# Down-projection product pipeline handled two expert chunks at a time: paired activation scratch, loads, gating, high and low parts

A Trainium2 kernel in raw Bass, reviewed for correctness before it was run.

## The reference

~~~python
import math
import jax, jax.numpy as jnp
from jax import lax
import numpy as np
D_MODEL = 1024
BATCH = 1
SEQ = 512
DEPTH = 1
DEC_BATCH = 8
DEC_SEQ = 4
PAST_LEN = 4096
PAGE_SIZE = 128
N_HEADS_A = 4
D_A = D_MODEL
HEAD_DIM = D_A // N_HEADS_A
CHUNK = 64
D_B = D_MODEL
CONV_WIDTH = 3
N_KEYS = 128
N_EXPERTS = N_KEYS * N_KEYS
N_RHEADS = 8
D_KEY = 256
D_HALF = D_KEY // 2
TOPK = 16
TOKEN_BLOCK = 128
EPS = 1e-6
IN_COLS = 4 * D_A + 2 * N_HEADS_A + 3 * D_B + 2 * D_MODEL
kernel_name = "hybrid_mlstm_shortconv_peer_step"
def _split_points():
    sizes = (D_A, D_A, D_A, D_A, N_HEADS_A, N_HEADS_A, D_B, D_B, D_B, D_MODEL, D_MODEL)
    return tuple(np.cumsum(sizes)[:-1].tolist())
def rmsnorm(x, g):
    x32 = x.astype(jnp.float32)
    y = x32 * lax.rsqrt(jnp.mean(x32 * x32, axis=-1, keepdims=True) + EPS)
    return (y * g.astype(jnp.float32)).astype(x.dtype)
def mlstm_chunkwise(q, k, v, i_pre, logf, c0, n0, m0):
    b, s, h, d = q.shape
    L = math.gcd(s, CHUNK)
    nc = s // L
    def chunks_vec(t):
        return t.astype(jnp.float32).reshape(b, nc, L, h, d).transpose(1, 0, 3, 2, 4)
    def chunks_gate(t):
        return t.reshape(b, nc, L, h).transpose(1, 0, 3, 2)
    causal = jnp.tril(jnp.ones((L, L), dtype=bool))
    def step(carry, xs):
        c, n, m = carry
        qc, kc, vc, ic, fc = xs
        bcum = jnp.cumsum(fc, axis=-1)
        dmat = bcum[..., :, None] - bcum[..., None, :] + ic[..., None, :]
        dmat = jnp.where(causal, dmat, -jnp.inf)
        inter = bcum + m[..., None]
        m_row = jnp.maximum(inter, jnp.max(dmat, axis=-1))
        w = jnp.exp(dmat - m_row[..., None])
        a = jnp.exp(inter - m_row)
        sw = jnp.einsum('bhtd,bhsd->bhts', qc, kc) * w
        num = a[..., None] * jnp.einsum('bhvk,bhtk->bhtv', c, qc) + jnp.einsum('bhts,bhsv->bhtv', sw, vc)
        den = a * jnp.einsum('bhk,bhtk->bht', n, qc) + jnp.sum(sw, axis=-1)
        hout = num / jnp.maximum(jnp.abs(den), jnp.exp(-m_row))[..., None]
        m_new = m_row[..., -1]
        decay = jnp.exp(bcum[..., -1:] - bcum + ic - m_new[..., None])
        a_end = jnp.exp(bcum[..., -1] + m - m_new)
        c_new = a_end[..., None, None] * c + jnp.einsum('bhs,bhsv,bhsk->bhvk', decay, vc, kc)
        n_new = a_end[..., None] * n + jnp.einsum('bhs,bhsk->bhk', decay, kc)
        return (c_new, n_new, m_new), hout
    carry0 = (c0.astype(jnp.float32), n0.astype(jnp.float32), m0.astype(jnp.float32))
    xs = (chunks_vec(q), chunks_vec(k), chunks_vec(v), chunks_gate(i_pre), chunks_gate(logf))
    (c1, n1, m1), hs = lax.scan(step, carry0, xs)
    hs = hs.transpose(1, 0, 3, 2, 4).reshape(b, s, h, d)
    return hs, c1, n1, m1
def short_conv(u, buf, w):
    s = u.shape[1]
    ext = jnp.concatenate([buf.astype(u.dtype), u], axis=1)
    y = ext[:, 0:s] * w[0]
    for j in range(1, CONV_WIDTH):
        y = y + ext[:, j:j + s] * w[j]
    return y, ext[:, s:]
def hybrid_mixer(h, c0, n0, m0, buf0, w_in, b_if, head_norm, w_out_a, w_out_b, conv_w, w_o):
    bsz, s, _ = h.shape
    proj = jnp.einsum('bsd,dc->bsc', h, w_in)
    q, k, v, o, ig, fg, cb, cc, cx, ga, gb = jnp.split(proj, _split_points(), axis=-1)
    def heads(t):
        return t.reshape(bsz, s, N_HEADS_A, HEAD_DIM)
    i_pre = (ig + b_if[:N_HEADS_A]).astype(jnp.float32)
    logf = jax.nn.log_sigmoid((fg + b_if[N_HEADS_A:]).astype(jnp.float32))
    hcell, c1, n1, m1 = mlstm_chunkwise(heads(q), heads(k) * (HEAD_DIM ** -0.5), heads(v), i_pre, logf, c0, n0, m0)
    hn = hcell * lax.rsqrt(jnp.mean(hcell * hcell, axis=-1, keepdims=True) + EPS) * head_norm.astype(jnp.float32)
    ha = (jax.nn.sigmoid(heads(o).astype(jnp.float32)) * hn).astype(h.dtype).reshape(bsz, s, D_A)
    ya = jnp.einsum('bsc,cd->bsd', ha, w_out_a)
    conv_y, buf1 = short_conv(cc * cx, buf0, conv_w)
    yb = jnp.einsum('bsc,cd->bsd', cb * conv_y, w_out_b)
    merged = jax.nn.sigmoid(ga) * ya + jax.nn.sigmoid(gb) * yb
    out = jnp.einsum('bsd,de->bse', merged, w_o)
    return out, c1, n1, m1, buf1
def peer(h, w_query, keys1, keys2, expert_u, expert_v):
    shp = h.shape
    t = h.reshape(-1, D_MODEL)
    n_tok = t.shape[0]
    pad = (-n_tok) % TOKEN_BLOCK
    t = jnp.pad(t, ((0, pad), (0, 0)))
    blocks = t.reshape(-1, TOKEN_BLOCK, D_MODEL)
    def block_fn(xb):
        qb = jnp.einsum('td,dc->tc', xb, w_query).reshape(TOKEN_BLOCK, N_RHEADS, 2, D_HALF)
        s1 = jnp.einsum('thd,hkd->thk', qb[:, :, 0], keys1).astype(jnp.float32)
        s2 = jnp.einsum('thd,hkd->thk', qb[:, :, 1], keys2).astype(jnp.float32)
        v1, i1 = lax.top_k(s1, TOPK)
        v2, i2 = lax.top_k(s2, TOPK)
        cand = (v1[..., :, None] + v2[..., None, :]).reshape(TOKEN_BLOCK, N_RHEADS, TOPK * TOPK)
        cand_idx = (i1[..., :, None] * N_KEYS + i2[..., None, :]).reshape(TOKEN_BLOCK, N_RHEADS, TOPK * TOPK)
        best, pos = lax.top_k(cand, TOPK)
        idx = jnp.take_along_axis(cand_idx, pos, axis=-1)
        gate = jax.nn.softmax(best, axis=-1)
        u = expert_u[idx]
        act = jax.nn.gelu(jnp.einsum('thkd,td->thk', u, xb).astype(jnp.float32), approximate=False)
        vv = expert_v[idx]
        return jnp.einsum('thk,thkd->td', (gate * act).astype(xb.dtype), vv)
    out = lax.map(block_fn, blocks).reshape(-1, D_MODEL)[:n_tok]
    return out.reshape(shp)
def setup_inputs(seed: int = 0) -> dict:
    key = jax.random.key(seed)
    ks = jax.random.split(key, 24)
    f32 = jnp.float32
    nrm = lambda k, shp, sc: jax.random.normal(k, shp, f32) * sc
    return {
        "x_prompt": nrm(ks[0], (BATCH, SEQ, D_MODEL), 1.0),
        "x_sample": nrm(ks[1], (DEC_BATCH, DEC_SEQ, D_MODEL), 1.0),
        "state_mlstm_C": nrm(ks[2], (DEPTH, DEC_BATCH, N_HEADS_A, HEAD_DIM, HEAD_DIM), HEAD_DIM ** -0.5),
        "state_mlstm_n": nrm(ks[3], (DEPTH, DEC_BATCH, N_HEADS_A, HEAD_DIM), 0.1),
        "state_mlstm_m": nrm(ks[4], (DEPTH, DEC_BATCH, N_HEADS_A), 1.0),
        "state_conv": nrm(ks[5], (DEPTH, DEC_BATCH, CONV_WIDTH - 1, D_B), 1.0),
        "norm_mix": 1.0 + nrm(ks[6], (DEPTH, D_MODEL), 0.05),
        "w_in": nrm(ks[7], (DEPTH, D_MODEL, IN_COLS), D_MODEL ** -0.5),
        "b_if": jnp.concatenate([nrm(ks[8], (DEPTH, N_HEADS_A), 0.1),
                                 3.0 + nrm(ks[9], (DEPTH, N_HEADS_A), 0.5)], axis=-1),
        "head_norm": 1.0 + nrm(ks[10], (DEPTH, N_HEADS_A, HEAD_DIM), 0.05),
        "w_out_a": nrm(ks[11], (DEPTH, D_A, D_MODEL), D_A ** -0.5),
        "w_out_b": nrm(ks[12], (DEPTH, D_B, D_MODEL), D_B ** -0.5),
        "conv_w": nrm(ks[13], (DEPTH, CONV_WIDTH, D_B), CONV_WIDTH ** -0.5),
        "w_o": nrm(ks[14], (DEPTH, D_MODEL, D_MODEL), D_MODEL ** -0.5),
        "norm_ffn": 1.0 + nrm(ks[15], (DEPTH, D_MODEL), 0.05),
        "w_query": nrm(ks[16], (DEPTH, D_MODEL, N_RHEADS * D_KEY), D_MODEL ** -0.5),
        "sub_keys1": nrm(ks[17], (DEPTH, N_RHEADS, N_KEYS, D_HALF), D_HALF ** -0.5),
        "sub_keys2": nrm(ks[18], (DEPTH, N_RHEADS, N_KEYS, D_HALF), D_HALF ** -0.5),
        "expert_u": nrm(ks[19], (DEPTH, N_EXPERTS, D_MODEL), D_MODEL ** -0.5),
        "expert_v": nrm(ks[20], (DEPTH, N_EXPERTS, D_MODEL), N_RHEADS ** -0.5),
        "norm_final": 1.0 + nrm(ks[21], (D_MODEL,), 0.05),
    }
def reference(x_prompt, x_sample, state_mlstm_C, state_mlstm_n, state_mlstm_m, state_conv,
              norm_mix, w_in, b_if, head_norm, w_out_a, w_out_b, conv_w, w_o,
              norm_ffn, w_query, sub_keys1, sub_keys2, expert_u, expert_v, norm_final):
    xp, xs = x_prompt, x_sample
    cp_l, np_l, mp_l, bp_l = [], [], [], []
    cs_l, ns_l, ms_l, bs_l = [], [], [], []
    for l in range(DEPTH):
        mix_w = (w_in[l], b_if[l], head_norm[l], w_out_a[l], w_out_b[l], conv_w[l], w_o[l])
        hp = rmsnorm(xp, norm_mix[l])
        yp, cp, np_, mp, bp = hybrid_mixer(
            hp,
            jnp.zeros((BATCH, N_HEADS_A, HEAD_DIM, HEAD_DIM), jnp.float32),
            jnp.zeros((BATCH, N_HEADS_A, HEAD_DIM), jnp.float32),
            jnp.zeros((BATCH, N_HEADS_A), jnp.float32),
            jnp.zeros((BATCH, CONV_WIDTH - 1, D_B), hp.dtype),
            *mix_w)
        xp = xp + yp
        hs = rmsnorm(xs, norm_mix[l])
        ys, cs, ns, ms, bs = hybrid_mixer(hs, state_mlstm_C[l], state_mlstm_n[l], state_mlstm_m[l],
                                          state_conv[l], *mix_w)
        xs = xs + ys
        peer_w = (w_query[l], sub_keys1[l], sub_keys2[l], expert_u[l], expert_v[l])
        xp = xp + peer(rmsnorm(xp, norm_ffn[l]), *peer_w)
        xs = xs + peer(rmsnorm(xs, norm_ffn[l]), *peer_w)
        cp_l.append(cp.astype(state_mlstm_C.dtype)); np_l.append(np_.astype(state_mlstm_n.dtype))
        mp_l.append(mp.astype(state_mlstm_m.dtype)); bp_l.append(bp.astype(state_conv.dtype))
        cs_l.append(cs.astype(state_mlstm_C.dtype)); ns_l.append(ns.astype(state_mlstm_n.dtype))
        ms_l.append(ms.astype(state_mlstm_m.dtype)); bs_l.append(bs.astype(state_conv.dtype))
    y_prompt = rmsnorm(xp, norm_final)
    y_sample = rmsnorm(xs, norm_final)
    c_p = jnp.stack(cp_l, 0)
    n_p = jnp.stack(np_l, 0)
    m_p = jnp.stack(mp_l, 0)
    conv_p = jnp.stack(bp_l, 0)
    c_s = jnp.stack(cs_l, 0)
    n_s = jnp.stack(ns_l, 0)
    m_s = jnp.stack(ms_l, 0)
    conv_s = jnp.stack(bs_l, 0)
    return (y_prompt, y_sample, c_p, n_p, m_p, conv_p, c_s, n_s, m_s, conv_s)
_drawn_inputs = setup_inputs
def setup_inputs(seed=0):
    import zlib
    import numpy as np
    out = dict(_drawn_inputs(seed))
    spreads = {}
    factors = {}
    for name, (base, spread) in spreads.items():
        noise = np.random.default_rng([zlib.crc32(name.encode()), seed]).standard_normal(out[name].shape)
        drawn = base * np.exp(spread * noise) if base else spread * noise
        out[name] = __import__('jax').numpy.asarray(drawn.astype(out[name].dtype))
    for name, factor in factors.items():
        out[name] = (out[name] * factor).astype(out[name].dtype)
    return out
~~~

## The kernel before

This version passed the check below.

Parts that the change does not touch are left out, as marked.

~~~python
from contextlib import ExitStack
import concourse.bass as bass
from concourse import mybir
F32 = mybir.dt.float32
F32R = mybir.dt.float32r
BF16 = mybir.dt.bfloat16
U32 = mybir.dt.uint32
ALU = mybir.AluOpType
ACT = mybir.ActivationFunctionType
AX_X = mybir.AxisListType.X
P = 128
D = 1024
KT = D // P
SEQ = 512
NSEQ, DSEQ = 8, 4
NSAM = NSEQ * DSEQ
NTOK = SEQ + NSAM
HALF = NTOK // 2
H = 4
DH = D // H
HT = DH // P
SB = SEQ // P
NB = SB + 1
RH = 8
NKEY = 128
TOPK = 16
EPS = 1e-6
NEG = -3.0e38
CHUNKS = NKEY
RING = 4
T_Q, T_K, T_V, T_GB, T_GA, T_CONV = (KT * n for n in range(6))
T_WB, T_O, T_WA, T_WO, T_WQ = (T_CONV + KT * n for n in range(3, 8))
T_U = T_WQ + 2 * RH
T_VV = T_U + CHUNKS
T_END = T_VV + CHUNKS
AHEAD = RING - 1
NG = 128
NX = 32
ND = NTOK - NG - NX
B_START = (0, P, 2 * P, ND + NX, ND)
B_SIZE = (P, P, P, NG, NX)
B_GATHER, B_EXTRA = 3, 4
B_DENSE = (0, 1, 2)
ROUTED = (B_GATHER,) + B_DENSE + (B_EXTRA,)
SLOTS = RH * TOPK
FOLD = P // NX
XSLOTS = SLOTS // FOLD
DOTS = SLOTS + XSLOTS
FETCHES = 2 * DOTS
AREA = 64
CAND = AREA + 4 * (TOPK - 4)
UNIT = 4
GROUPS = 12
GTOK = ND // GROUPS
UPG = GTOK // UNIT
PAIR = 2 * UNIT
PAIRS = ND // PAIR
U1 = 44
SPAN = 5
T_L = T_U + U1
SPREAD_TILES = (3, 10, 18, 26, 34)
EXP_TILES = (6, 13, 21, 29, 37)
TURN_TILES = (17, 25, 33)
ROUTE_DOTS = 4
FETCH_TILES = (9, 17, 25, 33)
GRING = 4
ARING = 2
GSET = 8
OH = 3
BANKS_FREED = (4, 5, 6, 7, 1, 3, 0, 2)
UNITS_PER_TILE = 2
# ... lines 72 to 77 left out
def rows_of():
    n, out, last = ROUTE_DOTS * len(FETCH_TILES), {}, None
    for t in range(U1 - AHEAD, CHUNKS - 1):
        if last is not None and t < last + 3:
            continue
        m = 1 if t % 4 == 0 else 2
# ... lines 84 to 90 left out
OUTS = {
# ... lines 92 to 95 left out
def build(nc, x, urows, vrows, wtiles, wgate, keysT, c0T, n0T, m0, conv0, vecs, bif, outs):
    ctx = ExitStack()
    with ctx:
        def sem(name):
            return ctx.enter_context(nc.semaphore(name))
        A = KT * NTOK * 4
# ... lines 102 to 123 left out
        G_MIX, G_HEAD, G_CONV, G_FFN, G_FINAL = 0, 1, 2, 5, 6
# ... lines 125 to 138 left out
        R = [R0 + k * A for k in range(8)]
        T0 = R0 + 8 * A
        TSIZE = nc.sbuf_usable_end - T0
# ... lines 142 to 146 left out
        X = act_buf("x_in", 0)
        H_hi, H_lo = act_buf("h_hi", 1, F32R), act_buf("h_lo", 2, F32R)
        Q, K = act_buf("q", 3), act_buf("k", 4)
        VT = act_buf("v_feature", 0)
        HN = act_buf("hn", 0)
# ... lines 152 to 157 left out
        SG = put("sg", [P, 2 * KT, 2, HALF], F32, R[5])
# ... lines 159 to 171 left out
        GB = R[5]
# ... lines 173 to 175 left out
        W = [put(f"w_sc{n}", [P, SB * SEQ - P * (SB * (SB - 1) // 2)], F32, T0 + 4352 + n * 5120)
# ... lines 177 to 181 left out
        STR = 4
        c0_ring = [put(f"c0_ring{n}", [P, HT, DH], F32, L0 + n * 2048) for n in range(STR)]
        cn_ring = [put(f"cn_ring{n}", [P, HT, DH], F32, T0 + 4352 + 5248 + n * 2048) for n in range(STR)]
        assert 4352 + 5248 + STR * 2048 <= TSIZE and 2 * D * 4 + STR * 2048 <= A
        km = [put(f"km{n}", [3 * NSAM, DH], F32R, T0 + n * 1024) for n in range(2)]
        k3 = put("k3", [3 * NSAM, D], F32R, R[4])
# ... lines 188 to 190 left out
        ROWS = [slice(n * NSAM, (n + 1) * NSAM) for n in range(3)]
# ... lines 192 to 216 left out
        ind = [put(f"ind{b}", [P, 2 * RH, TOPK], U32, E0 + 46080 + b * 1024) for b in range(NB)]
        G_st = [put(f"g_st{n}", [P, NKEY, GTOK], F32, E0 + n * NKEY * GTOK * 4) for n in range(2)]
        e0 = E0 + 51200
        spare = E0 + 2 * NKEY * GTOK * 4
        erow = [put(f"erow{n}", [P, D], F32, e0 + n * 4096) for n in range(GRING)]
        e0 += GRING * 4096
        h_tok = put("h_tok", [P, D], F32, e0)
        y_tok = put("y_tok", [P, D], F32, e0)
        e0 += 4096
        A_ring = [put(f"a_ring{n}", [P, ND], F32, e0 + n * ND * 4) for n in range(ARING)]
        e0 += ARING * ND * 4
        ht_x = put("ht_x", [P, KT, P], F32, e0)
        i21T = put("i21T", [P, 2, ND], F32, e0)
        gT = put("gT", [P, ND], F32, e0 + 2 * ND * 4)
        e0 += 3 * ND * 4
        h_x = put("h_x", [P, D], F32, e0)
        y_x = put("y_x", [P, D], F32, e0)
        e0 += 4096
        oh_at = (e0, e0 + 8192, spare)
        O2A1 = [put(f"o2a1_{n}", [P, 2, PAIR, NKEY], F32, oh_at[n]) for n in range(OH)]
        O2 = [t[:, 0, :, :] for t in O2A1]
        A1 = [t[:, 1, :, :] for t in O2A1]
        P_lo = [put(f"p_lo{n}", [P, ND], F32R, e0 + n * ND * 4) for n in range(4)]
        ht_g = put("ht_g", [P, KT, NG], F32, R[6] + 8192)
        t1 = e0
        small = {}
        for name, dt in (("indf", F32), ("best", F32), ("pos", U32), ("p2", U32), ("p4", U32), ("p3", U32), ("p12", U32),
                         ("m12", F32), ("e1_0", F32), ("e2_0", F32), ("gate_0", F32),
                         ("e1_1", F32), ("e2_1", F32), ("gate_1", F32), ("zsum", F32)):
            n = 2 * RH if name == "indf" else RH
            small[name] = put(name, [P, n, TOPK if name != "zsum" else 1], dt, t1)
            t1 += n * TOPK * 4
        assert t1 <= e0 + 16384 and spare + 16384 <= E0 + 51200 and R[6] + 8192 + KT * NG * 4 <= R[3] + 51200 + GRING * 4096
        e0 += 16384
        row_idx = put("row_idx", [P, SLOTS], U32, e0)
        row_gate = put("row_gate", [P, SLOTS], F32, e0 + 512)
        row_act = put("row_act", [P, SLOTS], F32, e0 + 1024)
        e0 += 1536
        x_idx = put("x_idx", [P, XSLOTS], U32, e0)
        x_gate = put("x_gate", [P, XSLOTS], F32, e0 + 128)
        x_act = put("x_act", [P, XSLOTS], F32, e0 + 256)
        unfold = put("unfold", [P, NX], F32, e0 + 384)
        place16 = put("place16", [P, TOPK, TOPK], BF16, e0 + 512)
        assert e0 + 1024 <= nc.sbuf_usable_end, (e0 + 1024, nc.sbuf_usable_end)
        first, last = GROUPS % 2, (GROUPS - 1) % 2
        pa_at = E0 + first * NKEY * GTOK * 4
        PA = [put(f"pa{n}", [P, ND], F32, pa_at + n * ND * 4) for n in range(4)]
        PG = [put(f"pg{n}", [P, GROUPS, GSET * GTOK], F32, (E0 + last * NKEY * GTOK * 4, spare)[n]) for n in range(2)]
        P_hi = [put(f"p_hi{n}", [P, ND], F32R, pa_at + (4 + n) * ND * 4) for n in range(4)]
        assert 8 * ND <= NKEY * GTOK and GSET * ND <= NKEY * GTOK and spare + GSET * ND * 4 <= E0 + 51200
        assert TSIZE >= 15 * 1024, TSIZE
        A_dram = nc.dram_tensor("a_scratch", (CHUNKS, P, ND), F32).ap()
        G_dram = nc.dram_tensor("g_scratch", (GROUPS, P, NKEY, GTOK), F32).ap()
        pair = [ctx.enter_context(nc.psum_tensor(f"pair{n}", [P, 1024], F32)) for n in range(4)]
        pv = [t[:, :].rearrange("p (a b) -> p a b", a=2)[:, :, 0:HALF] for t in pair]
        def bank(n):
            return pair[n // 2][:, 512 * (n % 2):512 * (n % 2) + 512]
        x_in = [sem(f"x_loaded{k}") for k in range(KT)]
        vec_in, consts_in = sem("vec_loaded"), sem("consts_loaded")
        xh_made, xl_made, rs_made = sem("xh_made"), sem("xl_made"), sem("rs_made")
        wg_in = sem("gate_weights_loaded")
        raw_in = [sem(f"raw_loaded{r}") for r in range(RING)]
        hi_made = sem("weights_hi_made")
        lo_made = sem("weights_lo_made")
# ... lines 281 to 313 left out
        keys_in = sem("keys_loaded")
        sc_done, sc_used = sem("scores_done"), sem("scores_used")
        ind_made, ind_spread = sem("sub_indices_made"), sem("sub_indices_spread")
        sm_arg, sm_exp, choice_made = sem("softmax_arg"), sem("softmax_exp"), sem("choice_made")
        ct_done, ct_used = sem("choice_turned"), sem("choice_kept")
        htok_done, idx_made = sem("h_turned"), sem("row_indices_made")
        rows_in = [sem(f"rows_in{n}") for n in range(GRING)]
        rows_used, row_gelu = sem("rows_used"), sem("row_gelu")
        onehot_made, onehot_gated = sem("onehot_made"), sem("onehot_gated")
        g_done, g_used = sem("gate_units_done"), sem("gate_units_used")
        g_stored = [sem(f"g_stored{n}") for n in range(2)]
        a_stored = [sem(f"a_stored{n}") for n in range(ARING)]
        pa_in = [sem(f"pa_in{n}") for n in range(4)]
        pg_in = [sem(f"pg_in{n}") for n in range(2)]
        p_made, p_hi_made, p_lo_made = sem("p_made"), sem("p_hi_made"), sem("p_lo_made")
        down_done, y_used, yt_done = sem("down_done"), sem("y_used"), sem("y_turned")
        y_made, stored = sem("y_made"), sem("stored")
        def wait_lo(eng, t):
            if t < T_L:
                eng.wait_ge(lo_made, t + 1)
            else:
                eng.wait_ge(lo2_made, t - T_L + 1)
        block = ctx.enter_context(nc.Block())
        @block.sync
        def _(sp):
# ... lines 339 to 379 left out
            load_tiles((T_CONV + RING) // RING, (T_WA + RING) // RING)
            sp.wait_ge(out_used, T_WA + 2)
            sp.dma_start(flat(X_again), x).then_inc(xa_in, 16)
            load_tiles((T_WA + RING) // RING, (T_WO + RING) // RING)
            sp.wait_ge(t_lo, KT * 3)
            sp.dma_start(keys_sb[:, :, :], keysT).then_inc(keys_in, 16)
            load_tiles((T_WO + RING) // RING, (T_L + RING) // RING)
            def load_late(t):
                wait_lo(sp, t - RING)
                sp.dma_start(w_raw[t % RING][:, :, :], wtiles[t]).then_inc(raw_in[t % RING], 16)
            for t in range(T_L + RING, T_VV):
                load_late(t)
            def load_a(c):
                sp.wait_ge(a_stored[c % ARING], 16 * (c // ARING + 1))
                sp.dma_start(PA[c % 4][:, :], A_dram[c]).then_inc(pa_in[c % 4], 16)
            def load_g(k):
                sp.dma_start(PG[k % 2][:, :, :],
                             G_dram[:, :, GSET * k:GSET * (k + 1), :].rearrange("g p c t -> p g (c t)")).then_inc(pg_in[k % 2], 16)
            sp.wait_ge(g_stored[first], 16 * (GROUPS // 2))
            for c in range(4):
                load_a(c)
                load_late(T_VV + c)
                if c == 0:
                    sp.wait_ge(g_stored[last], 16 * ((GROUPS + 1) // 2))
                    load_g(0)
            load_g(1)
            for c in range(4, CHUNKS):
                load_late(T_VV + c)
                sp.wait_ge(p_lo_made, c - 3)
                load_a(c)
                if c % GSET == GSET - 1 and c + 1 < CHUNKS:
                    sp.wait_ge(p_made, c + 1 - GSET)
                    load_g(c // GSET + 1)
            n_out = 0
            for name, src, ready, count in (
                ("o_np", np_sb[:, :], n_used, H), ("o_mp", mp_sb[:, :], rows_made, 1),
                ("o_ms", ms_sb[:, :], rows_made, 1), ("o_ns", ns_sb[:, :, :], sam_hn, 1),
                ("o_convp", convp_sb[:, :, :], t_lo, KT), ("o_convs", convs_sb[:, :, :, :], t_lo, KT),
            ):
                sp.wait_ge(ready, count)
                sp.dma_start(outs[name], src).then_inc(stored, 16)
                n_out += 1
            for n, k in enumerate(BANKS_FREED):
                sp.wait_ge(y_made, n + 1)
                sp.dma_start(outs["o_y"][:, k, :], X2[:, k, :, :].rearrange("p a b -> p (a b)")).then_inc(stored, 16)
# ... lines 425 to 430 left out
        def _(pool):
# ... lines 432 to 465 left out
            def fetch(n):
# ... lines 467 to 472 left out
                pool.indirect_dma_start(out=erow[n % GRING][:, :], out_offset=None, in_=table[:, :],
                                        in_offset=bass.IndirectOffsetOnAxis(ap=column, axis=0)
                                        ).then_inc(rows_in[n % GRING], 16)
            for t in range(U1):
# ... lines 477 to 486 left out
        def _(pe):
            def project(i, t, hi, lo, before=None, after=None):
# ... lines 489 to 491 left out
                for k in range(KT):
                    if before is not None:
                        before(k)
                    for w, xs in ((w_hi, (hi, lo)), (w_lo, (hi,))):
                        for x_part in xs:
                            for a in range(2):
                                mm = nc.tensor.matmul(out[:, 512 * a:512 * a + HALF], w[r][:, k, :],
                                                      x_part[:, k, a, :], start=(k == 0 and w is w_hi and x_part is hi),
                                                      stop=(k == KT - 1 and w is w_lo))
                    if k == KT - 1:
                        mm.then_inc(tile_done, 1)
                    if after is not None:
                        after(k)
            def project_all(t0, n, hi, lo, ready=None):
                if ready is not None:
                    for r in range(RING):
                        project(0, t0 + r, hi, lo, before=lambda k: r == 0 and pe.wait_ge(ready[0], ready[1] + k + 1))
                with pe.Fori(0 if ready is None else 1, n // RING) as i:
                    for r in range(RING):
# ... lines 511 to 524 left out
            for k in range(KT):
                pe.wait_ge(hl_made, k + 1)
                for w, xs in ((wg_hi, (H_hi, H_lo)), (wg_lo, (H_hi,))):
                    for x_part in xs:
                        for a in range(2):
                            mm = nc.tensor.matmul(pair[3][:, 512 * a:512 * a + HALF], w[:, k, :], x_part[:, k, a, :],
                                                  start=(k == 0 and w is wg_hi and x_part is H_hi),
                                                  stop=(k == KT - 1 and w is wg_lo))
            mm.then_inc(gate_done, 1)
            project_all(T_K, KT, H_hi, H_lo)
# ... lines 535 to 638 left out
            for h in range(H):
                for v in range(HT):
                    nc.tensor.matmul(bank(5)[:, (h * HT + v) * NSAM:(h * HT + v + 1) * NSAM],
                                     v_sam[0:NSAM, h * DH + v * P:h * DH + (v + 1) * P], Ws[:, h, :],
                                     start=(h == 0 and v == 0), stop=False, skip_group_check=True)
            pe.sem_inc(upd_done, 2)
            pe.wait_ge(sam_al, 1)
# ... lines 646 to 662 left out
            with pe.Fori(0, H) as i:
                for r in range(RING):
                    def after(k):
                        u, rest = divmod(k + 1, KT // UNITS_PER_TILE)
                        if rest == 0:
                            state_unit(i, UNITS_PER_TILE * r + u - 1)
# ... lines 669 to 697 left out
            for r in range(RING):
                project(0, T_WQ + r, H_hi, H_lo, before=lambda k: r == 0 and pe.wait_ge(hl_made, KT + k + 1))
                if r:
                    scores(0, r - 1)
# ... lines 702 to 725 left out
            def turn_choice(m):
# ... lines 727 to 733 left out
                mm.then_inc(ct_done, 1)
            for c in range(CHUNKS):
                t = T_U + c
                r, out, two = t % RING, pair[t % 2], pair_of(c)
                wait_lo(pe, t)
                pe.wait_ge(out_used, t + 1)
                for k in range(KT):
                    for w, x_part in ((w_hi, H_hi), (w_hi, H_lo), (w_lo, H_hi)):
                        mm = nc.tensor.matmul(out[:, 0:ND], w[r][:, k, :], flat(x_part)[:, k, 0:ND],
                                              start=(k == 0 and w is w_hi and x_part is H_hi),
                                              stop=(k == KT - 1 and w is w_lo))
                    if k == KT - 1:
                        mm.then_inc(tile_done, 1)
                    if two is not None and k % 4 == 3:
                        gate_unit(2 * two + k // 4)
                if c in TURN_TILES:
                    turn_choice(TURN_TILES.index(c))
            pe.wait_ge(g_used, GROUPS * UPG)
            pe.wait_ge(ct_used, 1 + len(B_DENSE))
            for c in range(CHUNKS):
                r, s = (T_VV + c) % RING, c % 4
                wait_lo(pe, T_VV + c)
                pe.wait_ge(p_lo_made, c + 1)
                for n, d in enumerate(BANKS_FREED):
                    if c == 0 and d in (0, 2):
                        pe.wait_ge(out_used, T_VV + 1 + d // 2)
                    for w, x_part in ((w_hi, P_hi), (w_hi, P_lo), (w_lo, P_hi)):
                        mm = nc.tensor.matmul(bank(d)[:, 0:ND], w[r][:, d, :], x_part[s][:, :],
                                              start=(c == 0 and w is w_hi and x_part is P_hi),
                                              stop=(c == CHUNKS - 1 and w is w_lo))
                    if c == CHUNKS - 1 or n == KT - 1:
                        mm.then_inc(down_done, 1)
                    if c == CHUNKS - 1 and n == KT // 2 - 1:
                        pe.wait_ge(y_used, 2)
                        pe.wait_ge(rows_used, FETCHES)
                        for j, k in enumerate((4, 5, 6, 7, 0, 1, 2, 3)):
                            mm = nc.tensor.transpose(bank(4 + j // 4)[:, (j % 4) * NG:(j % 4 + 1) * NG],
                                                     y_tok[0:NG, k * P:(k + 1) * P], ident[0:NG, 0:NG])
                            if j % 4 == 3:
                                mm.then_inc(yt_done, 1)
# ... lines 774 to 781 left out
        def _(act):
# ... lines 783 to 787 left out
            def weights_hi(i, t):
                r = t % RING
                act.wait_ge(raw_in[r], i * 16 + 16 * (t // RING + 1))
                if t >= RING or not isinstance(i, int):
                    act.wait_ge(tile_done, i * RING + (t - RING + 1))
                nc.scalar.activation(w_hi[r][:, :, :], w_raw[r][:, :, :], ACT.Copy).then_inc(hi_made, 1)
            def tile_phase(t0, n, step):
                with act.Fori(0, n // RING) as i:
# ... lines 796 to 810 left out
            def high_parts(base, ks=range(KT)):
                for k in ks:
                    act.wait_ge(ht_made, base + k + 1)
                    if base:
                        tokens = ht[k % 2][:, :, :].rearrange("p a b -> p (a b)")
                        nc.scalar.activation(ht_g[:, k, :], tokens[:, ND + NX:NTOK], ACT.Copy)
                        nc.scalar.activation(ht_x[:, k, :].rearrange("p (s t) -> p s t", s=FOLD),
                                             tokens[:, ND:ND + NX].unsqueeze(1).broadcast_to([P, FOLD, NX]), ACT.Copy)
                    nc.scalar.activation(H_hi[:, k, :, :], ht[k % 2][:, :, :], ACT.Copy).then_inc(hh_made, 1)
            act.wait_ge(vec_in, 16)
            for k in range(KT):
                act.wait_ge(x_in[k], 16)
                nc.scalar.activation(XG_hi[:, k, :, :], X[:, k, :, :], ACT.Copy,
                                     scale=vec[:, G_MIX, k:k + 1]).then_inc(xh_made, 1)
                if k == KT // 2:
# ... lines 826 to 831 left out
            for t in range(T_Q, T_K):
                weights_hi(0, t + AHEAD)
                high_parts(0, range(3 * (t - 1), min(KT, 3 * t)) if t else ())
                if t == 4:
                    act.wait_ge(wg_in, 16)
                    nc.scalar.activation(wg_hi[:, :, :], wg_raw[:, :, :], ACT.Copy).then_inc(wg_hi_made, 1)
            for t in range(T_K, T_V):
                weights_hi(0, t + AHEAD)
# ... lines 840 to 844 left out
                wait_tile(0, t)
                nc.scalar.activation(K[:, t - T_K, :, :], pv[t % 2], ACT.Copy, scale=float(DH) ** -0.5).then_inc(out_used, 1)
                if t == T_K + 3:
                    act.wait_ge(row_args, 3)
# ... lines 849 to 854 left out
            for n in range(2 * NB):
                b, q = divmod(n, 2)
                rows = P if b < SB else NSAM
                act.wait_ge(tr_done, 2 * n + 1)
                dst = K_tok[:, b, :] if b < SB else k_sam[0:NSAM, :]
                nc.scalar.activation(dst[:, q * 512:(q + 1) * 512], bank(4 + (2 * n) % 4)[0:rows, :],
                                     ACT.Copy).then_inc(tr_k_used, 1)
            def decays(h):
                w_off = 0
# ... lines 864 to 870 left out
            for h in range(H):
# ... lines 872 to 886 left out
                nc.scalar.activation(C_out[:, :, :], bank(4).rearrange("p (k v) -> p k v", k=HT),
                                     ACT.Copy).then_inc(cout_made, 1)
                act.wait_ge(cout_made, h + 1)
                act.dma_start(outs["o_cp"][h], C_out[:, :, :]).then_inc(cout_stored, 16)
# ... lines 891 to 895 left out
            nc.scalar.activation(alpha_s[:, :, :], bank(1)[:, 0:P].rearrange("p (h t) -> p h t", h=H),
                                 ACT.Copy).then_inc(sam_al, 1)
            for rows in ROWS[0:2]:
                nc.scalar.activation(k3[rows, :], k_sam[0:NSAM, :], ACT.Copy).then_inc(kv_hi, 1)
            act.wait_ge(sam_arg, 1)
            nc.scalar.activation(Ws[:, :, :], Ws[:, :, :], ACT.Exp, scale=-1.0).then_inc(sam_exp, 1)
            act.wait_ge(vd_made, 1)
            for rows in ROWS[0:3:2]:
                nc.scalar.activation(v3[rows, :], vd[:, :], ACT.Copy).then_inc(kv_hi, 1)
            def step_sigmoid(i, t0, r):
                wait_tile(i, t0 + r)
# ... lines 907 to 917 left out
            with act.Fori(0, 2) as i:
                for m in range(4):
                    for q in range(3):
                        t = 3 * m + q
                        weights_hi(3 * i, T_CONV + t + AHEAD)
                        if q == 0:
                            wait_tile(3 * i, T_CONV + t)
                            act.wait_ge(cc_used, i * 4 + (m + 1))
                            nc.scalar.activation(cc_t[:, :, :], pv[t % 2], ACT.Copy).then_inc(out_used, 1)
                        if q == 2:
                            act.wait_ge(t_made, i * 4 + (m + 1))
                            nc.scalar.activation(S_hi[:, i * 4 + m, :, :], tmp[m % 2][:, :, :],
                                                 ACT.Copy).then_inc(t_hi, 1)
            tile_phase(T_WB, KT, lambda i, t0, r: None)
            act.wait_ge(t_lo, KT)
            def step_o(i, t0, r):
                wait_tile(i, t0 + r)
                nc.scalar.activation(so_t[r % 2][:, :, :], pv[r % 2], ACT.Sigmoid).then_inc(out_used, 1)
                act.wait_ge(t_made, i * RING + (KT + r + 1))
                nc.scalar.activation(S_hi[:, i * RING + r, :, :], tmp[r % 2][:, :, :], ACT.Copy).then_inc(t_hi, 1)
            tile_phase(T_O, KT, step_o)
            def step_merge(i, t0, r):
                act.wait_ge(t_made, i * RING + (2 * KT + r + 1))
                nc.scalar.activation(M_hi[:, i * RING + r, :, :], tmp[r % 2][:, :, :], ACT.Copy).then_inc(t_hi, 1)
            tile_phase(T_WA, KT, step_merge)
            def step_square(i, t0, r):
# ... lines 944 to 949 left out
            def step_query(i, t0, r):
                wait_tile(i, t0 + r)
                act.wait_ge(sc_done, i * RING + (r + 1))
                nc.scalar.activation(qT[r % 2][:, :, :], pv[r % 2], ACT.Copy).then_inc(out_used, 1)
                if r:
                    keep_scores(i, r - 1)
                else:
                    keep_scores_before(i)
            def keep_scores(i, r):
                act.wait_ge(sc_done, i * RING + (r + 3))
                at = pair[2 + r % 2]
                nc.scalar.activation(S_all[:, 0:B_GATHER, i * RING + r, :],
                                     at[:, 0:B_GATHER * P].rearrange("p (b k) -> p b k", k=NKEY), ACT.Copy)
                for b in range(B_GATHER, NB):
                    n = B_SIZE[b]
                    ins = nc.scalar.activation(S_all[0:n, b, i * RING + r, :], at[0:n, b * P:(b + 1) * P], ACT.Copy)
                ins.then_inc(sc_used, 1)
            def keep_scores_before(i):
# ... lines 968 to 977 left out
            def spread_indices(k):
                n = B_SIZE[ROUTED[k]]
                act.wait_ge(ind_made, k + 1)
                nc.scalar.activation(ind_x[0:n, :, :, :], small["indf"][0:n, :, :].unsqueeze(3)
                                     .broadcast_to([n, 2 * RH, TOPK, TOPK]), ACT.Copy).then_inc(ind_spread, 1)
            def softmax_exp(k):
                n = B_SIZE[ROUTED[k]]
# ... lines 985 to 987 left out
            def keep_unit(n):
                act.wait_ge(g_done, n + 1)
                g, col = n // UPG, UNIT * (n % UPG)
                if g >= 2 and col == 0:
                    act.wait_ge(g_stored[g % 2], 16 * (g // 2))
                nc.scalar.activation(G_st[g % 2][:, :, col:col + UNIT], bank(4 + n % 4).rearrange("p (q k) -> p k q", q=UNIT),
                                     ACT.Copy).then_inc(g_used, 1)
                if n % UPG == UPG - 1:
                    act.wait_ge(g_used, n + 1)
                    act.dma_start(G_dram[g], G_st[g % 2][:, :, :]).then_inc(g_stored[g % 2], 16)
            def gate_onehots(m):
                act.wait_ge(onehot_made, m + 1)
                for q in range(PAIR):
                    t = PAIR * m + q
                    ins = nc.scalar.activation(A1[m % OH][:, q, :], A1[m % OH][:, q, :], ACT.Copy, scale=gT[:, t:t + 1])
                    if q % UNIT == UNIT - 1:
                        ins.then_inc(onehot_gated, 1)
            def expert_act(c):
                t = T_U + c
                act.wait_ge(tile_done, t + 1)
                if c >= ARING:
                    act.wait_ge(a_stored[c % ARING], 16 * (c // ARING))
                nc.scalar.activation(A_ring[c % ARING][:, :], pair[t % 2][:, 0:ND], ACT.Gelu).then_inc(out_used, 1)
                act.wait_ge(out_used, t + 3)
                act.dma_start(A_dram[c], A_ring[c % ARING][:, :]).then_inc(a_stored[c % ARING], 16)
            def product_hi(c):
                act.wait_ge(p_made, c + 1)
                if c >= 4:
                    act.wait_ge(down_done, c - 3)
                nc.scalar.activation(P_hi[c % 4][:, :], PA[c % 4][:, :], ACT.Copy).then_inc(p_hi_made, 1)
            last_dot = rows_of()[1]
            for c in range(CHUNKS):
                two = pair_of(c)
                weights_hi(0, T_U + c + AHEAD)
                if c in SPREAD_TILES:
                    spread_indices(SPREAD_TILES.index(c))
                if c in EXP_TILES:
                    softmax_exp(EXP_TILES.index(c))
                if pair_of(c + 1) is not None:
                    gate_onehots(pair_of(c + 1))
                if c == last_dot + 2:
                    act.wait_ge(rows_used, DOTS)
                    nc.scalar.activation(row_act[:, :], row_act[:, :], ACT.Gelu)
                    nc.scalar.activation(x_act[:, :], x_act[:, :], ACT.Gelu).then_inc(row_gelu, 1)
                if two is not None:
                    keep_unit(2 * two)
                if c == CHUNKS - 1:
                    product_hi(0)
                    product_hi(1)
                expert_act(c)
                if two is not None:
                    keep_unit(2 * two + 1)
            for c in range(CHUNKS):
                t = T_VV + c + AHEAD
                if t < T_END:
                    act.wait_ge(raw_in[t % RING], 16 * (t // RING + 1))
                    if c:
                        act.wait_ge(down_done, c)
                    else:
                        act.wait_ge(tile_done, T_VV)
                    nc.scalar.activation(w_hi[t % RING][:, :, :], w_raw[t % RING][:, :, :], ACT.Copy).then_inc(hi_made, 1)
                if c + 2 < CHUNKS:
                    product_hi(c + 2)
            squares(X2, BANKS_FREED, lambda k: (y_used, 7 if k >= 4 else 4 + BANKS_FREED.index(k)), sq_final)
            std(2 * KT, 3)
        @block.vector
        def _(dve):
            links = [0]
            def link(ins):
                links[0] += 1
                ins.then_inc(dve_chain, 1)
                dve.wait_ge(dve_chain, links[0])
            def inverse(base):
                dve.wait_ge(std_made, base // KT + 1)
                link(nc.vector.reciprocal(rs[:, :, :], rs[:, :, :]))
# ... lines 1063 to 1094 left out
            F = slice(32, 32 + H)
            HS = slice(0, H)
# ... lines 1097 to 1153 left out
            for n in range(2 * NB):
                b, q = divmod(n, 2)
                rows = P if b < SB else NSAM
                dve.wait_ge(tr_done, 2 * n + 2)
# ... lines 1158 to 1185 left out
            for h in range(H):
# ... lines 1187 to 1207 left out
                ins.then_inc(head_done, 1)
            def heads(ap):
                return ap.rearrange("p (h t) -> p h t", h=H)
            dve.wait_ge(sb_done, 1)
# ... lines 1212 to 1494 left out
                nc.vector.memset(y_x[:, :], 0.0)
                nc.vector.tensor_tensor(x_gate[:, :], x_gate[:, :], x_act[:, :], ALU.mult)
                link(nc.vector.tensor_tensor(row_gate[:, :], row_gate[:, :], row_act[:, :], ALU.mult))
            def add_row(n):
                if n == DOTS:
                    begin_rows()
                g, v = erow[n % GRING], n - DOTS
                y, weight = (y_tok, row_gate[:, v:v + 1]) if v < SLOTS else (y_x, x_gate[:, v - SLOTS:v - SLOTS + 1])
                dve.wait_ge(rows_in[n % GRING], 16 * (n // GRING + 1))
                dve.wait_ge(rows_used, n)
                nc.vector.scalar_tensor_tensor(out=y[:, :], in0=g[:, :], scalar=weight, in1=y[:, :], op0=ALU.mult,
                                               op1=ALU.add).then_inc(rows_used, 1)
            def gated(c):
                s = c % 4
                k, j = divmod(c, GSET)
                dve.wait_ge(pa_in[s], 16 * (c // 4 + 1))
                dve.wait_ge(pg_in[k % 2], 16 * (k // 2 + 1))
                rows_of_group = PA[s][:, :].rearrange("p (g t) -> p g t", g=GROUPS)
                nc.vector.tensor_tensor(rows_of_group, rows_of_group, PG[k % 2][:, :, j * GTOK:(j + 1) * GTOK],
                                        ALU.mult).then_inc(p_made, 1)
            def gated_lo(c):
                s = c % 4
                dve.wait_ge(p_hi_made, c + 1)
                nc.vector.tensor_tensor(P_lo[s][:, :], PA[s][:, :], P_hi[s][:, :].bitcast(F32),
                                        ALU.subtract).then_inc(p_lo_made, 1)
            rows, _, early = rows_of()
            for t in range(U1 - AHEAD, CHUNKS):
                low_part(T_U + t + AHEAD)
                if pair_of(t + 2) is not None:
                    onehots(pair_of(t + 2))
                for n in range(*rows.get(t, (0, 0))):
                    if n < DOTS:
                        dot(n)
                    else:
                        add_row(n)
                if t == CHUNKS - 2:
                    gated(0)
                    gated(1)
            dve.wait_ge(g_done, 2 * PAIRS)
            for c in range(2):
                gated_lo(c)
            n = early
            for c in range(CHUNKS):
                if c + AHEAD < CHUNKS:
                    low_part(T_VV + c + AHEAD)
                if c + 2 < CHUNKS:
                    gated(c + 2)
                while (n < FETCHES) and (n - early) * (CHUNKS - 4) < (c + 1) * (FETCHES - early):
                    add_row(n)
                    n += 1
                if c + 2 < CHUNKS:
                    gated_lo(c + 2)
            for n, d in enumerate(BANKS_FREED):
                dve.wait_ge(down_done, CHUNKS + n)
                nc.vector.tensor_tensor(flat(X2)[:, d, 0:ND], bank(d)[:, 0:ND], flat(X2)[:, d, 0:ND],
                                        ALU.add).then_inc(y_used, 1)
                if n == KT // 2 - 1:
                    for j, q in enumerate((1, 0)):
                        dve.wait_ge(yt_done, j + 1)
                        nc.vector.tensor_tensor(flat(X2)[:, 4 * q:4 * q + 4, ND + NX:NTOK],
                                                bank(4 + j)[:, 0:4 * NG].rearrange("p (k t) -> p k t", t=NG),
                                                flat(X2)[:, 4 * q:4 * q + 4, ND + NX:NTOK], ALU.add).then_inc(y_used, 1)
                    dve.wait_ge(yt_done, 3)
                    nc.vector.tensor_tensor(flat(X2)[:, :, ND:ND + NX], bank(6)[:, 0:KT * NX].rearrange("p (k t) -> p k t", t=NX),
                                            flat(X2)[:, :, ND:ND + NX], ALU.add).then_inc(y_used, 1)
            inverse(2 * KT)
            for k in BANKS_FREED:
                nc.vector.scalar_tensor_tensor(out=X2[:, k, :, :], in0=X2[:, k, :, :], scalar=vec[:, G_FINAL, k:k + 1],
                                               in1=rs[:, :, :], op0=ALU.mult, op1=ALU.mult).then_inc(y_made, 1)
def kernel(**inputs):
# ... lines 1565 to 1576 left out
    stream = np.concatenate([
        tiles(q), tiles(k), tiles(v), tiles(gb), tiles(ga), conv, tiles(a["w_out_b"][0]), tiles(o),
        tiles(a["w_out_a"][0]), tiles(a["w_o"][0]), tiles(a["w_query"][0]), tiles(a["expert_u"][0].T),
        a["expert_v"][0].reshape(CHUNKS, P, KT, P)])
    wgate = np.zeros((D, P), np.float32)
    wgate[:, 0:H] = ig
# ... lines 1583 to 1605 left out
    ins = [nc.dram_tensor(f"in_{n}", t.shape, mybir.dt.from_np(t.dtype), kind="ExternalInput").ap()
           for n, t in arrays.items()]
    outs = {n: nc.dram_tensor(n, s, F32, kind="ExternalOutput").ap() for n, s in OUTS.items()}
# ... lines 1609 to 1623 left out
~~~

## The change

The second half of the expert phase multiplies stored activations by gates and splits each product into high and low parts for the matmuls. The change does this for two chunks per step. `A_dram`, `PA`, `P_hi` and `P_lo` gain a dimension of two, and each engine issues one load, one multiply, one copy and one subtract per pair. This halves the number of small DMAs, Vector and Scalar instructions and semaphore hops, while the SBUF footprint and the matmul order stay the same.

~~~diff
--- before.py
+++ after.py
@@ -235,9 +235,9 @@
         oh_at = (e0, e0 + 8192, spare)
         O2A1 = [put(f"o2a1_{n}", [P, 2, PAIR, NKEY], F32, oh_at[n]) for n in range(OH)]
         O2 = [t[:, 0, :, :] for t in O2A1]
         A1 = [t[:, 1, :, :] for t in O2A1]
-        P_lo = [put(f"p_lo{n}", [P, ND], F32R, e0 + n * ND * 4) for n in range(4)]
+        P_lo = [put(f"p_lo{n}", [P, 2, ND], F32R, e0 + n * 2 * ND * 4) for n in range(2)]
         ht_g = put("ht_g", [P, KT, NG], F32, R[6] + 8192)
         t1 = e0
         small = {}
         for name, dt in (("indf", F32), ("best", F32), ("pos", U32), ("p2", U32), ("p4", U32), ("p3", U32), ("p12", U32),
@@ -259,14 +259,14 @@
         place16 = put("place16", [P, TOPK, TOPK], BF16, e0 + 512)
         assert e0 + 1024 <= nc.sbuf_usable_end, (e0 + 1024, nc.sbuf_usable_end)
         first, last = GROUPS % 2, (GROUPS - 1) % 2
         pa_at = E0 + first * NKEY * GTOK * 4
-        PA = [put(f"pa{n}", [P, ND], F32, pa_at + n * ND * 4) for n in range(4)]
+        PA = [put(f"pa{n}", [P, 2, ND], F32, pa_at + n * 2 * ND * 4) for n in range(2)]
         PG = [put(f"pg{n}", [P, GROUPS, GSET * GTOK], F32, (E0 + last * NKEY * GTOK * 4, spare)[n]) for n in range(2)]
-        P_hi = [put(f"p_hi{n}", [P, ND], F32R, pa_at + (4 + n) * ND * 4) for n in range(4)]
+        P_hi = [put(f"p_hi{n}", [P, 2, ND], F32R, pa_at + (4 + 2 * n) * ND * 4) for n in range(2)]
         assert 8 * ND <= NKEY * GTOK and GSET * ND <= NKEY * GTOK and spare + GSET * ND * 4 <= E0 + 51200
         assert TSIZE >= 15 * 1024, TSIZE
-        A_dram = nc.dram_tensor("a_scratch", (CHUNKS, P, ND), F32).ap()
+        A_dram = nc.dram_tensor("a_scratch", (CHUNKS // 2, P, 2, ND), F32).ap()
         G_dram = nc.dram_tensor("g_scratch", (GROUPS, P, NKEY, GTOK), F32).ap()
         pair = [ctx.enter_context(nc.psum_tensor(f"pair{n}", [P, 1024], F32)) for n in range(4)]
         pv = [t[:, :].rearrange("p (a b) -> p a b", a=2)[:, :, 0:HALF] for t in pair]
         def bank(n):
@@ -322,9 +322,9 @@
         onehot_made, onehot_gated = sem("onehot_made"), sem("onehot_gated")
         g_done, g_used = sem("gate_units_done"), sem("gate_units_used")
         g_stored = [sem(f"g_stored{n}") for n in range(2)]
         a_stored = [sem(f"a_stored{n}") for n in range(ARING)]
-        pa_in = [sem(f"pa_in{n}") for n in range(4)]
+        pa_in = [sem(f"pa_in{n}") for n in range(2)]
         pg_in = [sem(f"pg_in{n}") for n in range(2)]
         p_made, p_hi_made, p_lo_made = sem("p_made"), sem("p_hi_made"), sem("p_lo_made")
         down_done, y_used, yt_done = sem("down_done"), sem("y_used"), sem("y_turned")
         y_made, stored = sem("y_made"), sem("stored")
@@ -388,29 +388,32 @@
                 wait_lo(sp, t - RING)
                 sp.dma_start(w_raw[t % RING][:, :, :], wtiles[t]).then_inc(raw_in[t % RING], 16)
             for t in range(T_L + RING, T_VV):
                 load_late(t)
-            def load_a(c):
-                sp.wait_ge(a_stored[c % ARING], 16 * (c // ARING + 1))
-                sp.dma_start(PA[c % 4][:, :], A_dram[c]).then_inc(pa_in[c % 4], 16)
+            def load_a(i):
+                for c in (2 * i, 2 * i + 1):
+                    sp.wait_ge(a_stored[c % ARING], 16 * (c // ARING + 1))
+                sp.dma_start(PA[i % 2][:, :, :], A_dram[i]).then_inc(pa_in[i % 2], 16)
             def load_g(k):
                 sp.dma_start(PG[k % 2][:, :, :],
                              G_dram[:, :, GSET * k:GSET * (k + 1), :].rearrange("g p c t -> p g (c t)")).then_inc(pg_in[k % 2], 16)
             sp.wait_ge(g_stored[first], 16 * (GROUPS // 2))
-            for c in range(4):
-                load_a(c)
-                load_late(T_VV + c)
-                if c == 0:
+            for i in range(2):
+                load_a(i)
+                load_late(T_VV + 2 * i)
+                if i == 0:
                     sp.wait_ge(g_stored[last], 16 * ((GROUPS + 1) // 2))
                     load_g(0)
+                load_late(T_VV + 2 * i + 1)
             load_g(1)
-            for c in range(4, CHUNKS):
-                load_late(T_VV + c)
-                sp.wait_ge(p_lo_made, c - 3)
-                load_a(c)
-                if c % GSET == GSET - 1 and c + 1 < CHUNKS:
-                    sp.wait_ge(p_made, c + 1 - GSET)
-                    load_g(c // GSET + 1)
+            for i in range(2, CHUNKS // 2):
+                load_late(T_VV + 2 * i)
+                sp.wait_ge(p_lo_made, i - 1)
+                load_a(i)
+                load_late(T_VV + 2 * i + 1)
+                if 2 * i % GSET == GSET - 2 and 2 * i + 2 < CHUNKS:
+                    sp.wait_ge(p_made, i + 1 - GSET // 2)
+                    load_g(2 * i // GSET + 1)
             n_out = 0
             for name, src, ready, count in (
                 ("o_np", np_sb[:, :], n_used, H), ("o_mp", mp_sb[:, :], rows_made, 1),
                 ("o_ms", ms_sb[:, :], rows_made, 1), ("o_ns", ns_sb[:, :, :], sam_hn, 1),
@@ -750,16 +753,16 @@
                     turn_choice(TURN_TILES.index(c))
             pe.wait_ge(g_used, GROUPS * UPG)
             pe.wait_ge(ct_used, 1 + len(B_DENSE))
             for c in range(CHUNKS):
-                r, s = (T_VV + c) % RING, c % 4
+                r, s = (T_VV + c) % RING, c // 2 % 2
                 wait_lo(pe, T_VV + c)
-                pe.wait_ge(p_lo_made, c + 1)
+                pe.wait_ge(p_lo_made, c // 2 + 1)
                 for n, d in enumerate(BANKS_FREED):
                     if c == 0 and d in (0, 2):
                         pe.wait_ge(out_used, T_VV + 1 + d // 2)
                     for w, x_part in ((w_hi, P_hi), (w_hi, P_lo), (w_lo, P_hi)):
-                        mm = nc.tensor.matmul(bank(d)[:, 0:ND], w[r][:, d, :], x_part[s][:, :],
+                        mm = nc.tensor.matmul(bank(d)[:, 0:ND], w[r][:, d, :], x_part[s][:, c % 2, :],
                                               start=(c == 0 and w is w_hi and x_part is P_hi),
                                               stop=(c == CHUNKS - 1 and w is w_lo))
                     if c == CHUNKS - 1 or n == KT - 1:
                         mm.then_inc(down_done, 1)
@@ -1008,14 +1011,14 @@
                 if c >= ARING:
                     act.wait_ge(a_stored[c % ARING], 16 * (c // ARING))
                 nc.scalar.activation(A_ring[c % ARING][:, :], pair[t % 2][:, 0:ND], ACT.Gelu).then_inc(out_used, 1)
                 act.wait_ge(out_used, t + 3)
-                act.dma_start(A_dram[c], A_ring[c % ARING][:, :]).then_inc(a_stored[c % ARING], 16)
-            def product_hi(c):
-                act.wait_ge(p_made, c + 1)
-                if c >= 4:
-                    act.wait_ge(down_done, c - 3)
-                nc.scalar.activation(P_hi[c % 4][:, :], PA[c % 4][:, :], ACT.Copy).then_inc(p_hi_made, 1)
+                act.dma_start(A_dram[c // 2][:, c % 2, :], A_ring[c % ARING][:, :]).then_inc(a_stored[c % ARING], 16)
+            def product_hi(i):
+                act.wait_ge(p_made, i + 1)
+                if i >= 2:
+                    act.wait_ge(down_done, 2 * i - 2)
+                nc.scalar.activation(P_hi[i % 2][:, :, :], PA[i % 2][:, :, :], ACT.Copy).then_inc(p_hi_made, 1)
             last_dot = rows_of()[1]
             for c in range(CHUNKS):
                 two = pair_of(c)
                 weights_hi(0, T_U + c + AHEAD)
@@ -1032,9 +1035,8 @@
                 if two is not None:
                     keep_unit(2 * two)
                 if c == CHUNKS - 1:
                     product_hi(0)
-                    product_hi(1)
                 expert_act(c)
                 if two is not None:
                     keep_unit(2 * two + 1)
             for c in range(CHUNKS):
@@ -1045,10 +1047,10 @@
                         act.wait_ge(down_done, c)
                     else:
                         act.wait_ge(tile_done, T_VV)
                     nc.scalar.activation(w_hi[t % RING][:, :, :], w_raw[t % RING][:, :, :], ACT.Copy).then_inc(hi_made, 1)
-                if c + 2 < CHUNKS:
-                    product_hi(c + 2)
+                if c % 2 == 0 and c + 2 < CHUNKS:
+                    product_hi(c // 2 + 1)
             squares(X2, BANKS_FREED, lambda k: (y_used, 7 if k >= 4 else 4 + BANKS_FREED.index(k)), sq_final)
             std(2 * KT, 3)
         @block.vector
         def _(dve):
@@ -1503,20 +1505,18 @@
                 dve.wait_ge(rows_in[n % GRING], 16 * (n // GRING + 1))
                 dve.wait_ge(rows_used, n)
                 nc.vector.scalar_tensor_tensor(out=y[:, :], in0=g[:, :], scalar=weight, in1=y[:, :], op0=ALU.mult,
                                                op1=ALU.add).then_inc(rows_used, 1)
-            def gated(c):
-                s = c % 4
-                k, j = divmod(c, GSET)
-                dve.wait_ge(pa_in[s], 16 * (c // 4 + 1))
+            def gated(i):
+                k, j = divmod(2 * i, GSET)
+                dve.wait_ge(pa_in[i % 2], 16 * (i // 2 + 1))
                 dve.wait_ge(pg_in[k % 2], 16 * (k // 2 + 1))
-                rows_of_group = PA[s][:, :].rearrange("p (g t) -> p g t", g=GROUPS)
-                nc.vector.tensor_tensor(rows_of_group, rows_of_group, PG[k % 2][:, :, j * GTOK:(j + 1) * GTOK],
-                                        ALU.mult).then_inc(p_made, 1)
-            def gated_lo(c):
-                s = c % 4
-                dve.wait_ge(p_hi_made, c + 1)
-                nc.vector.tensor_tensor(P_lo[s][:, :], PA[s][:, :], P_hi[s][:, :].bitcast(F32),
+                by_group = PA[i % 2][:, :, :].rearrange("p q (g t) -> p q g t", g=GROUPS)
+                gates = PG[k % 2][:, :, j * GTOK:(j + 2) * GTOK].rearrange("p g (q t) -> p q g t", q=2)
+                nc.vector.tensor_tensor(by_group, by_group, gates, ALU.mult).then_inc(p_made, 1)
+            def gated_lo(i):
+                dve.wait_ge(p_hi_made, i + 1)
+                nc.vector.tensor_tensor(P_lo[i % 2][:, :, :], PA[i % 2][:, :, :], P_hi[i % 2][:, :, :].bitcast(F32),
                                         ALU.subtract).then_inc(p_lo_made, 1)
             rows, _, early = rows_of()
             for t in range(U1 - AHEAD, CHUNKS):
                 low_part(T_U + t + AHEAD)
@@ -1528,23 +1528,21 @@
                     else:
                         add_row(n)
                 if t == CHUNKS - 2:
                     gated(0)
-                    gated(1)
             dve.wait_ge(g_done, 2 * PAIRS)
-            for c in range(2):
-                gated_lo(c)
+            gated_lo(0)
             n = early
             for c in range(CHUNKS):
                 if c + AHEAD < CHUNKS:
                     low_part(T_VV + c + AHEAD)
-                if c + 2 < CHUNKS:
-                    gated(c + 2)
+                if c % 2 == 0 and c + 2 < CHUNKS:
+                    gated(c // 2 + 1)
                 while (n < FETCHES) and (n - early) * (CHUNKS - 4) < (c + 1) * (FETCHES - early):
                     add_row(n)
                     n += 1
-                if c + 2 < CHUNKS:
-                    gated_lo(c + 2)
+                if c % 2 == 0 and c + 2 < CHUNKS:
+                    gated_lo(c // 2 + 1)
             for n, d in enumerate(BANKS_FREED):
                 dve.wait_ge(down_done, CHUNKS + n)
                 nc.vector.tensor_tensor(flat(X2)[:, d, 0:ND], bank(d)[:, 0:ND], flat(X2)[:, d, 0:ND],
                                         ALU.add).then_inc(y_used, 1)
~~~

## The check

The check is the build for the chip, then a run in the instruction-level simulator with its race detector on. The run must end, and the outputs must be finite and agree with the reference within bounds. The ways it can end:

A. it passes
B. a data race: two accesses to the same memory (SBUF, PSUM or DRAM) that nothing orders, a PSUM bank conflict among them
C. a semaphore race: a wait that different increments can meet, or an increment or clear that is not ordered with a wait and can change what the wait sees
D. deadlock or hang: instructions wait on each other for ever, whether the build finds the cycle, the simulator stops, or the run times out
E. NaN or inf turns up in an output or on the way
F. wrong values: finite, but they differ from the reference by more than the check allows
G. a read of memory that was never written or still holds another tile's data, or an access out of bounds
H. the build refuses the kernel: no space, an operand or instruction that the hardware rules do not allow, or a check of the builder such as low-precision accumulation
I. the chip stops the program with an error

## The review, before the run

ND = 384, CHUNKS = 128, so there are 64 pairs. GSET = 8 means four pairs per gate block.

**SBUF layout.** `PA` takes pa_at + 0..6143 and `P_hi` takes 6144..12287, inside the 16384 bytes of `G_st[0]`. `P_lo` still takes 6144 bytes at `e0`. These are the same bytes as before. The overlay on `G_st[0]` is ordered by `sp.wait_ge(g_stored[first], 96)`, then `pa_in`, then `p_made`. `P_lo` over the one-hots is ordered by `dve.wait_ge(g_done, 2 * PAIRS)`.

**A_dram.** ACT stores chunk c to `A_dram[c // 2][:, c % 2, :]`. `load_a(i)` waits on both `a_stored` semaphores at 16(i+1), which covers chunks 2i and 2i+1.

**PA.** `load_a(i)` for i >= 2 waits `p_lo_made >= i - 1`, so `gated_lo(i-2)` is finished. That step had itself waited for `product_hi(i-2)`, so both readers are done. `gated(i)` waits `pa_in[i % 2] >= 16(i//2+1)`, which is exactly the number of loads into that slot.

**P_hi and P_lo.** `down_done` is c+1 after chunk c, for every chunk before the last. `product_hi(i)` waits 2i-2, meaning chunk 2i-3, the last reader of pair i-2, is finished. `gated_lo(i)` waits `p_hi_made >= i+1`, so `P_lo` inherits the same guard. PE waits `p_lo_made >= c//2+1` and reads slot `c // 2 % 2`, half `c % 2`.

**Trip counts.** `gated`, `product_hi` and `gated_lo` each run for pair 0, then for even c from 0 to 124 (pairs 1..63). `load_a` runs for 0, 1 and 2..63. `load_late` covers all 128 tiles.

**Deadlock.** Take Vector at c = 2m.
- `low_part(T_VV+2m+3)` needs the raw tile that SP loads after `load_a(m+1)`. That needs `p_lo_made >= m` and the low part of T_VV+2m-1, both made at c = 2m-4.
- ACT's weight copy and `product_hi(m+1)` both wait `down_done >= 2m`. PE chunk 2m-1 needs `p_lo_made >= m`, already met.
- `gated_lo(m+1)` then needs only `product_hi(m+1)`, which follows `gated(m+1)`.

No cycle appears. At the phase boundary, `gated(0)` needs `load_g(0)`, which still precedes `load_late(T_VV+1)` as before. ACT's `product_hi(0)` before `expert_act(127)` needs nothing later on ACT. `product_hi(1)` moves to c = 0 of the next loop, where Vector's first `gated_lo(1)` meets it.

**Gate blocks, the least trusted place.** `load_g(1)` is issued after the first loop and again at i = 3, because 6 // 8 + 1 = 1 and the `p_made` wait is 0. So `pg_in[1]` runs 16 ahead. `gated(12)`, with k = 3, waits for 32, which the duplicate already supplies. Its order against `load_g(3)` rests on `load_a(12)`, issued later on the same SP queue. The Trainium skill's DMA page says one queue does not guarantee completion order.

The earlier version has the same duplicate at c = 7 and the same reliance, and it passed. In the new order `load_g(k)` still precedes `load_a(4k)`. The issue also comes about six chunk iterations before the read: it follows the `gated_lo(9)` of c = 16, and `gated(12)` runs at c = 22. Overwrites are guarded: at i = 7, `p_made >= 4` means pairs 0..3 have read `PG[0]`. The change does not worsen this.

**Shapes.** `by_group` and `gates` are both [P, 2, 12, 32]. With j in {0, 2, 4, 6}, `(j + 2) * GTOK` is at most 256. Half q of `gates` is chunk 2i+q, matching `PA[:, q]`. There are three free dimensions per operand, consistent with the 3-D tensor_tensor layout in the Trainium skill's page on DVE scalar operands and state. The same-size bitcast of `P_hi` is legal on the 3-D view.

**Numerics.** Values, split and accumulation order are the same, and the start and stop flags are untouched. Every half is loaded before it is read.

Chances: A 90, B 3, C 1.5, D 2, E 0.5, F 1, G 0.5, H 1.5, I 0.

Forecast: A

## The result

The version failed with a data race.

~~~text
RaceCondition: Single-core race (core 0)
WRITE(pg1_228) without proper synchronization with prior op WRITE(pg1_228) that updates pg_in1 to 16, but this WRITE only waited on pg_in1 >= 0. Both are SDMA packets (numbered per (queue, engine) ring, over the whole run, in the order their producers registered them): prior is packets on HWDGE queue of SP (qSPDynamicHW) engines 0,1,2,3,4,5,6,7,8,9,10,11,12,13,14,15 (#327 on engine 0); current is packets on HWDGE queue of SP (qSPDynamicHW) engines 0,1,2,3,4,5,6,7,8,9,10,11,12,13,14,15 (#334 on engine 0): same ring (engine 0), but no packet from #327 up to (not including) #334 carries DMB or WB [cut]
Prior Instruction I-795 :  SP DMACopy out=[dt.float32@pg1_228_set:[[3072, 128], [256, 12], [1, 256]]] in=[dt.float32@g_scratch_set+256:[[4096, 128], [524288, 12], [1, 256]]] queue=qSPDynamicHW mode=Copy oob_is_err=True cce_op=AluOpType.bypass single_packet=False ant_dge_precooked=True  update:S[pg_in1]+=16
Current Instruction I-813 :  SP DMACopy wait:S[p_made]>=0 out=[dt.float32@pg1_228_set:[[3072, 128], [256, 12], [1, 256]]] in=[dt.float32@g_scratch_set+256:[[4096, 128], [524288, 12], [1, 256]]] queue=qSPDynamicHW mode=Copy oob_is_err=True cce_op=AluOpType.bypass single_packet=False ant_dge_precooked=True  update:S[pg_in1]+=16
~~~

## The repair

A later version passed the same check. Against the failing version:

~~~diff
--- before.py
+++ after.py
@@ -398,19 +398,18 @@
                              G_dram[:, :, GSET * k:GSET * (k + 1), :].rearrange("g p c t -> p g (c t)")).then_inc(pg_in[k % 2], 16)
             sp.wait_ge(g_stored[first], 16 * (GROUPS // 2))
             for i in range(2):
                 load_a(i)
                 load_late(T_VV + 2 * i)
                 if i == 0:
                     sp.wait_ge(g_stored[last], 16 * ((GROUPS + 1) // 2))
                     load_g(0)
                 load_late(T_VV + 2 * i + 1)
-            load_g(1)
             for i in range(2, CHUNKS // 2):
                 load_late(T_VV + 2 * i)
                 sp.wait_ge(p_lo_made, i - 1)
                 load_a(i)
                 load_late(T_VV + 2 * i + 1)
                 if 2 * i % GSET == GSET - 2 and 2 * i + 2 < CHUNKS:
                     sp.wait_ge(p_made, i + 1 - GSET // 2)
                     load_g(2 * i // GSET + 1)
             n_out = 0
~~~

## Why

**The double load.** SP issues gate block 1 twice. The first time is the bare `load_g(1)` after the two-trip loop. The second time is at i = 3 of the next loop: `2 * i % GSET == GSET - 2` holds (6 = 6), the wait is `i + 1 - GSET // 2` = 0, and the block is `2 * i // GSET + 1` = 1. Both loads write all of `PG[1]`.

**Matching the tool text.**
- The current instruction carries `wait:S[p_made]>=0`, which orders nothing.
- Both DMAs read `g_scratch_set+256`, and GSET · GTOK = 8 · 32 = 256.
- Between the two loads SP issues six DMAs: tile T_VV+4, pair 2, T_VV+5, T_VV+6, pair 3 and T_VV+7. That fits #327 and #334 at one ring number per DMA.

SP never waits on `pg_in`, so nothing direct orders the second write after the first.

**Why the same duplicate passed before.** The earlier version also issued block 1 twice, the second time at c = 7 with a `p_made` wait of 0. That load sat behind `sp.wait_ge(p_lo_made, c - 3)`, which is 4.
- `p_lo_made` = 4 needs `gated_lo(3)`, which needs `product_hi(3)`.
- ACT ran `product_hi(3)` in trip c = 1, after waiting on `raw_in` for tile T_VV+4.
- SP loaded that tile after the first `load_g(1)`, on the same queue.

The Trainium skill's page "DMA: Bandwidth & Descriptors" says an engine's semaphore increment lands only after that engine's earlier writes. If both DMAs use all 16 engines, a full count for T_VV+4 shows that the first gate load has landed.

After the change the wait at i = 3 is `p_lo_made >= 2`. That needs `product_hi(1)`, which now runs in ACT trip c = 0, behind the wait for T_VV+3. SP issued T_VV+3 before the first `load_g(1)`. The other wait, `wait_lo` inside `load_late(T_VV + 7)`, also concerns T_VV+3. Nothing issued after the first load is known to be complete, so the accidental order is lost.

**The repair.** It deletes one line, the early `load_g(1)`. The load at i = 3 stays and becomes the first write of block 1. It is still issued before `load_a(4)` and `gated(4)`.

This is a cure, not a silencer. Each block is loaded once, and `pg_in[1]` no longer runs 16 ahead. `gated(12)`'s wait for 32 now requires `load_g(3)` itself, where the duplicate used to satisfy it. From block 2 on, the overwrite waits (`p_made >= 4` at i = 7, and so on) imply that the old block was read, and therefore that its load had finished. The pairing of `PA`, `P_hi`, `P_lo` and `A_dram` is unchanged in the passing version, so the check found no fault in it.

**Not settled.** The tool message is cut after "DMB or WB", so the checker's exact rule for order on one ring is inferred. The account of why the earlier version passed rests on that rule and on the printed waits. No run isolates it.

## On a chip

Probably no harm from these two writes: both copy the same finished `G_dram` block to the same bytes, and the first reader, `gated(4)`, waits for `load_a(4)`, issued after both on the same queue. The extra 16 counts on `pg_in[1]` weaken that semaphore, but the reads are still covered by later `load_a` completions if the strongly ordered increment described above holds. This rests on the code and that rule; no chip run is shown.

## The review in hindsight

The review found the exact instruction: `load_g(1)` is issued "again at i = 3, because 6 // 8 + 1 = 1 and the `p_made` wait is 0". It then asked whether readers such as `gated(12)` could see a block too early, and wrote "Overwrites are guarded" from the case i = 7, which concerns `PG[0]`. It never asked what orders the second write of `PG[1]` after the first.

The step that went wrong is the inference from "The earlier version has the same duplicate at c = 7 and the same reliance, and it passed", which is true, to "The change does not worsen this". That assumed the waits ahead of the duplicate meant the same in both versions.

The printed lines show otherwise. Before, SP waited for `p_lo_made` = 4, which Vector reached only after ACT's `raw_in` wait for T_VV+4, a load issued after the first `load_g(1)`. After, it waits for `p_lo_made` = 2, which Vector can reach after ACT's wait for T_VV+3, issued before it. Following that one wait back to its last DMA in each version would have raised B well above 3.

## What to carry to other kernels

When a change batches steps, a wait that covers the same data may imply less about other engines' progress. For each wait, trace back which DMA completions it proves before and after. A buffer loaded twice needs an order between the two writes, not only between writer and reader, even when both write the same bytes. A wait for 0 orders nothing, and an inherited oddity that passed may have passed only through an accidental chain that the change moves.
